# A change to a kernel

A Trainium2 kernel in raw Bass for eight cores. Each change is traced through the code before it is run; then its result is given, and at the end why.

## The inputs

From the reference program:

~~~python
D_MODEL = 1024
BATCH = 8
SEQ = 2048
DEPTH = 2
HEAD_DIM = 64
CONV_CH = D_MODEL // 4
LRU_WIDTH = D_MODEL // 4
LRU_HEADS = LRU_WIDTH // HEAD_DIM
ATT_WIDTH = D_MODEL // 2
ATT_HEADS = ATT_WIDTH // HEAD_DIM
D_MIX = CONV_CH + LRU_WIDTH + ATT_WIDTH
D_IN_PROJ = 2 * CONV_CH + 2 * LRU_WIDTH + 3 * ATT_WIDTH
IN_SPLITS = (CONV_CH, 2 * CONV_CH, 2 * CONV_CH + LRU_WIDTH, 2 * CONV_CH + 2 * LRU_WIDTH,
             2 * CONV_CH + 2 * LRU_WIDTH + ATT_WIDTH, 2 * CONV_CH + 2 * LRU_WIDTH + 2 * ATT_WIDTH)
CONV_KERNEL = 31
LRU_CONV_KERNEL = 4
LRU_C = 8.0
DILATED_PATTERNS = ((128, 1), (512, 4), (2048, 16))
ROPE_THETA = 10000.0
N_MEM = 256
MEM_HEADS = 4
MEM_HEAD_DIM = D_MODEL // MEM_HEADS
D_FF = 2816
FFN_CONV_KERNEL = 3
EPS = 1e-6
def setup_inputs(seed: int = 0) -> dict:
    key = jax.random.key(seed)
    ks = iter(jax.random.split(key, 40))
    L = DEPTH
    f32 = jnp.float32
    def nrm(shape, fan_in):
        return jax.random.normal(next(ks), shape, f32) * (fan_in ** -0.5)
    def gain(shape):
        return 1.0 + 0.05 * jax.random.normal(next(ks), shape, f32)
    def bias(shape):
        return 0.02 * jax.random.normal(next(ks), shape, f32)
    x = jax.random.normal(next(ks), (BATCH, SEQ, D_MODEL), f32)
    mem = jax.random.normal(next(ks), (BATCH, N_MEM, D_MODEL), f32)
    u = jax.random.uniform(next(ks), (L, LRU_WIDTH), f32, 0.9, 0.999)
    a0 = u ** (1.0 / LRU_C)
    lru_lambda = jnp.log(a0) - jnp.log1p(-a0)
    blk = LRU_WIDTH // LRU_HEADS
    return {
        "x": x,
        "mem": mem,
        "g_mix_pre": gain((L, D_MODEL)),
        "w_in": nrm((L, D_MODEL, D_IN_PROJ), D_MODEL),
        "conv_w": nrm((L, CONV_KERNEL, CONV_CH), CONV_KERNEL),
        "conv_b": bias((L, CONV_CH)),
        "conv_ln_g": gain((L, CONV_CH)),
        "conv_ln_b": bias((L, CONV_CH)),
        "lru_conv_w": nrm((L, LRU_CONV_KERNEL, LRU_WIDTH), LRU_CONV_KERNEL),
        "lru_conv_b": bias((L, LRU_WIDTH)),
        "lru_w_a": nrm((L, LRU_HEADS, blk, blk), blk),
        "lru_b_a": bias((L, LRU_WIDTH)),
        "lru_w_i": nrm((L, LRU_HEADS, blk, blk), blk),
        "lru_b_i": bias((L, LRU_WIDTH)),
        "lru_lambda": lru_lambda,
        "w_out": nrm((L, D_MIX, D_MODEL), D_MIX),
        "g_mix_post": gain((L, D_MODEL)),
        "g_mem_pre": gain((L, D_MODEL)),
        "g_mem_kv": gain((L, D_MODEL)),
        "w_mem_q": nrm((L, D_MODEL, D_MODEL), D_MODEL),
        "w_mem_kv": nrm((L, D_MODEL, 2 * D_MODEL), D_MODEL),
        "w_mem_o": nrm((L, D_MODEL, D_MODEL), D_MODEL),
        "g_mem_post": gain((L, D_MODEL)),
        "g_ffn_pre": gain((L, D_MODEL)),
        "w_up": nrm((L, D_MODEL, 2 * D_FF), D_MODEL),
        "ffn_conv_w": nrm((L, FFN_CONV_KERNEL, 2 * D_FF), FFN_CONV_KERNEL),
        "ffn_conv_b": bias((L, 2 * D_FF)),
        "w_down": nrm((L, D_FF, D_MODEL), D_FF),
        "g_ffn_post": gain((L, D_MODEL)),
    }
~~~

## The kernel

This version passes the check below. Parts that the changes do not touch are left out, as marked.

~~~python
import contextlib
import numpy as np
import concourse.bass as bass
import concourse.mybir as mybir
from concourse.bass_utils import run_bass_kernel_spmd
F32 = mybir.dt.float32
BF16 = mybir.dt.bfloat16
AF = mybir.ActivationFunctionType
ALU = mybir.AluOpType
S = 2048
D = 1024
NL = 2
TB = 512
NTB = 4
NMEM = 256
DFF = 2816
NGC = 22
HT = 1024
# ... lines 19 to 24 left out
               ("conv_ln_b", 2), ("lru_conv_w", 8), ("lru_conv_b", 2), ("lru_b_a", 2), ("lru_b_i", 2),
               ("lru_lambda", 2), ("ffn_conv_w", 132), ("ffn_conv_b", 44)]:
    PC[_n] = _o
    _o += _w
NPAR = _o
# ... lines 30 to 36 stand in the diff
    return slice(tb * TB, (tb + 1) * TB)
def hts(h):
    return slice(h * HT, (h + 1) * HT)
class Book:
    def __init__(self, handles, past):
# ... lines 42 to 47 left out
    def hit(self, sem, *events, by=1):
        self.count[sem] += by
        for e in events:
            self.spot[e] = (sem, self.count[sem])
        return self.handles[sem], by
    def due(self, engine, *events):
        args = []
        for e in events:
            if self.past is None:
                continue
            sem, value = self.past.spot[e]
            if self.seen.get((engine, sem), 0) < value:
                self.seen[(engine, sem)] = value
                args.append((self.handles[sem], value))
        return args
    def open_tile(self, tile, banks=1, hold=False, at=None):
        b = self.next_bank if at is None else at
        while at is None and (b % banks or any(b + i in self.held for i in range(banks))):
            b = (b + 1) % 8
        self.next_bank = (b + banks) % 8
        emptied = []
        for i in range(b, b + banks):
            if i in self.in_bank and ("emptied", self.in_bank[i]) not in emptied:
                emptied.append(("emptied", self.in_bank[i]))
            self.in_bank[i] = tile
            if hold:
                self.held[i] = tile
        self.bank_of[tile] = b
        return b, emptied
# ... lines 77 to 80 left out
    def take(self, ring, n, key):
        held = self.rings.setdefault(ring, [])
        i = len(held)
        held.append(key)
        self.slot_of[(ring, key)] = i % n
        return i % n, [held[i - n]] if i >= n else []
    def slot(self, ring, key):
        return (self if self.past is None else self.past).slot_of.get((ring, key), 0)
class Weave:
    def __init__(self):
        self.sides = []
    def add(self, side, delay=0, every=1):
# ... lines 93 to 109 left out
class Weights:
    def __init__(self):
# ... lines 112 to 121 left out
        self.index = {w: n for n, w in enumerate(self.order)}
        self.asked = 0
    def slot(self, w):
        return self.index[w] % 4
def program(nc, bk, wts, dr, sb, psum):
# ... lines 127 to 134 stand in the diff
    G, WD, GT, UU, YFX, FIX = (sb[n] for n in ("G", "WD", "GT", "UU", "YFX", "FIX"))
    YFH = [HH[h].rearrange("p c t -> p (c t)").bitcast(F32).rearrange("p (c t) -> p c t", c=4) for h in range(2)]
    EPSAP, ONEAP = CST[:, 0:1], CST[:, 1:2]
    def par(l, name, i=0):
        c = PC[name] + i
        return PAR[:, l, c:c + 1]
    def pair(b):
        return psum[:, b * TB:b * TB + HT]
    def yf(h, c):
        return YFH[h][:, c, :] if c < 4 else YFX[h][:, c - 4, :]
    def mixed(kc):
        return CA[:, kc, :] if kc < 2 else (BG[:, kc - 2, :] if kc < 4 else QT[:, kc - 4, :])
    def yt(h, c):
        return YT[:, c, :]
    def pe_stat_y(pe, nm):
        tile = ("norm", nm)
        b, emptied = bk.open_tile(tile, 2, hold=True)
        for c in range(8):
            for w in bk.due("pe", ("consts",), ("sq", nm, c), *(emptied if c == 0 else [])):
                pe.wait_ge(*w)
            for tq in range(2):
                mm = pe.matmul(ps[b + tq], MEAN, SQY[:, bk.slot("sqy", (nm, c)), tbs(tq)], start=c == 0, stop=c == 7)
            mm.then_inc(*bk.hit("full", ("sq_used", nm, c), *([("full", tile)] if c == 7 else [])))
            yield
        bk.close_tile(tile)
    def pe_stat_x(pe, nm):
        tile = ("norm", nm)
        b, emptied = bk.open_tile(tile, 2, hold=True)
        for c in range(8):
            for tq in range(2):
                for w in bk.due("pe", ("consts",), ("sq", nm, c, tq), *(emptied if c == 0 else [])):
                    pe.wait_ge(*w)
                pe.matmul(ps[b + tq], MEAN, SQX[:, bk.slot("sqx", (nm, c, tq)), :], start=c == 0, stop=c == 7).then_inc(
                    *bk.hit("full", ("sq_used", nm, c, tq), *([("full", tile)] if c == 7 and tq == 1 else [])))
            yield
        bk.close_tile(tile)
    def act_root(act, nm, width=HT):
        tile = ("norm", nm)
        b = bk.bank(tile)
        slot, prev = bk.take("rs", 2, nm)
        for w in bk.due("act", ("consts",), ("full", tile), *[("rs_used", key) for key in prev]):
            act.wait_ge(*w)
        act.activation(out=RS[:, slot, 0:width], in_=psum[:, b * TB:b * TB + width], func=AF.Ln, bias=EPSAP, scale=1.0).then_inc(
# ... lines 178 to 180 left out
        act.activation(out=RS[:, slot, 0:width], in_=RS[:, slot, 0:width], func=AF.Exp, scale=-0.5).then_inc(
# ... lines 182 to 185 left out
    def act_pre(act, nm):
        l, kind, h = nm
        for c in range(8):
            for tq in range(2):
                slot, prev = bk.take("sqx", 4, (nm, c, tq))
                for w in bk.due("act", x_made(nm, c), *[("sq_used", *key) for key in prev]):
                    act.wait_ge(*w)
                act.activation(out=SQX[:, slot, :], in_=XH[h][:, c, tbs(tq)], func=AF.Square).then_inc(
# ... lines 194 to 205 left out
    def dve_pre(dve, nm):
        l, kind, h = nm
        for c in range(8):
            for w in bk.due("dve", ("rs", nm), x_made(nm, c), *h_free(nm)):
                dve.wait_ge(*w)
            dve.scalar_tensor_tensor(out=HH[h][:, c, :], in0=XH[h][:, c, :], scalar=par(l, "g_" + kind, c),
                                     in1=RS[:, bk.slot("rs", nm), :], op0=ALU.mult, op1=ALU.mult).then_inc(
                *bk.hit("h", ("h", l, kind, c, h), *([("rs_used", nm)] if c == 7 else [])))
            yield
    def dve_post(dve, nm, src):
# ... lines 216 to 223 left out
        for c in range(8):
# ... lines 225 to 228 left out
            dve.tensor_tensor(out=XH[h][:, c, :], in0=XH[h][:, c, :], in1=src(h, c), op=ALU.add).then_inc(
# ... lines 230 to 232 left out
        for _ in side:
            pass
    def pe_proj(pe, tile, w, rhs, events, used=False):
        b, emptied = bk.open_tile(tile)
        s = wts.slot(w)
        for kc in range(8):
            for x in bk.due("pe", *((("w", w), *emptied) if kc == 0 else ()), *events(kc)):
                pe.wait_ge(*x)
            mm = pe.matmul(ps[b], WS[:, s, kc, :], rhs(kc), start=kc == 0, stop=kc == 7)
        mm.then_inc(*bk.hit("full", ("full", tile), *([("w_used", w)] if used else [])))
    def pe_half(pe, tile, w, rhs, events):
        b, emptied = bk.open_tile(tile, 2)
        s = wts.slot(w)
        for tq in range(2):
            for kc in range(8):
                for x in bk.due("pe", *((("w", w), *emptied) if kc + tq == 0 else ()), *events(kc)):
                    pe.wait_ge(*x)
                mm = pe.matmul(ps[b + tq], WS[:, s, kc, :], rhs(kc, tq), start=kc == 0, stop=kc == 7)
        mm.then_inc(*bk.hit("full", ("full", tile), ("w_used", w)))
# ... lines 252 to 258 left out
    def pool_feed(pool, last):
        while wts.asked <= min(last, len(wts.order) - 1):
            n = wts.asked
            w = wts.order[n]
            for x in bk.due("pool", *([("w_used", wts.order[n - 4])] if n >= 4 else [])):
                pool.wait_ge(*x)
            pool.dma_start(out=WS[:, n % 4, :, :], in_=w_source(w)).then_inc(*bk.hit("ws%d" % (n % 4), ("w", w), by=16))
            wts.asked += 1
# ... lines 267 to 274 left out
    def act_y(act, l, kind, h, oc, dst, before):
        tile = ("y", l, kind, h, oc)
        nm = (l, kind, h)
        slot, prev = bk.take("sqy", 2, (nm, oc))
# ... lines 279 to 299 left out
    STEPS_FROM, STEPS, LATE = 5, 85, 35
    def steps_project(n):
        return [n - STEPS_FROM] if n >= STEPS_FROM else []
    def steps_mix(t):
        at = [LATE + (STEPS - LATE) * i // 80 for i in (t, t + 1)]
# ... lines 305 to 325 left out
    def pe_v(pe, l, blk):
        tile = ("v", l, blk)
        h, i = blk // 8, blk % 8
        b, emptied = bk.open_tile(tile)
        for kc in range(8):
            for w in bk.due("pe", *((("wv", l), *emptied) if kc == 0 else ()), ("h", l, "mix_pre", kc, h)):
                pe.wait_ge(*w)
            mm = pe.matmul(ps[b], HH[h][:, kc, 128 * i:128 * i + 128], WV[:, kc, :], start=kc == 0, stop=kc == 7)
        mm.then_inc(*bk.hit("full", ("full", tile)))
# ... lines 335 to 341 left out
        for n, (name, i, tb, _) in enumerate(slots(h)):
# ... lines 343 to 358 left out
    def act_v(act, l, blk):
# ... lines 360 to 362 left out
        act.copy(out=VS[:, blk % 2, :, :].rearrange("p a (c d) -> p a c d", c=3)[:, :, 0:3:2, :],
                 in_=ps[bk.bank(tile)].rearrange("p (a c d) -> p a c d", a=4, c=2)).then_inc(
            *bk.hit("vs", ("v_staged", l, blk), ("emptied", tile)))
    def act_a_gate(act, l, ch, tb):
        tile = ("a_gate", l, ch, tb)
        n = 4 * (tb // 2) + 2 * ch + tb % 2
        before = [("glu", l, *glu_at(n - 2))] if n >= 2 else [("y_used", l - 1, "ffn_post", 1, 7)] if l else []
        for w in bk.due("act", ("full", tile), *before):
            act.wait_ge(*w)
        act.activation(out=SGT[:, tb % 2, :], in_=ps[bk.bank(tile)], func=AF.Sigmoid).then_inc(
            *bk.hit("glu_s", ("glu_s", l, ch, tb), ("emptied", tile)))
    def act_b_x(act, l, ch, tb):
# ... lines 375 to 377 left out
        act.copy(out=BX[:, ch, 4 + tb * TB:4 + (tb + 1) * TB], in_=ps[bk.bank(tile)]).then_inc(
            *bk.hit("bx", ("bx", l, ch, tb), ("emptied", tile)))
    def act_b_gate(act, l, ch, tb):
# ... lines 381 to 383 left out
        act.activation(out=BG[:, ch, tbs(tb)], in_=ps[bk.bank(tile)], func=AF.Gelu_apprx_tanh).then_inc(
            *bk.hit("bg", ("bg", l, ch, tb), ("emptied", tile)))
    def act_diag(act, l, part):
# ... lines 387 to 389 left out
        for n in range(7 * part, min(7 * part + 7, 62)):
            ins = act.activation(out=DGS[:, n // 31, n % 31, :], in_=IDENT, func=AF.Identity, scale=par(l, "conv_w", n))
            if n % 31 == 30:
                ins.then_inc(*bk.hit("diag", ("diag", l, n // 31)))
# ... lines 394 to 397 left out
    def dve_project(dve, weave, l, h):
# ... lines 399 to 404 left out
        for n, (name, i, tb, _) in enumerate(slots(h)):
# ... lines 406 to 408 left out
            if h == 0 and n == 32:
# ... lines 410 to 412 left out
                dve.memset(UPB[:, :, 0:32], 0.0).then_inc(*bk.hit("glu", ("upad", l)))
                dve.memset(BX[:, :, 0:4], 0.0).then_inc(*bk.hit("glu", ("bpad", l)))
            if name == "a_val":
# ... lines 416 to 418 left out
                dve.tensor_tensor(out=UPB[:, i, 32 + tb * TB:32 + (tb + 1) * TB], in0=ps[bk.bank(tile)], in1=SGT[:, tb % 2, :],
                                  op=ALU.mult).then_inc(*bk.hit("glu", ("glu", l, i, tb), ("emptied", tile)))
# ... lines 421 to 428 left out
    def moved(l, h):
        return [("moved", l, h, n) for n in range(8)]
    def dve_rope(dve, l, h, g, tq, qk):
        tb = 2 * h + tq
        n, slot = rotation(h, g, tq, qk)
        for i, (ab, cs) in enumerate(((0, 0), (1, 1), (0, 1), (1, 0))):
# ... lines 435 to 437 left out
            dve.tensor_tensor(out=RT[:, i, :], in0=ps[bk.bank(tile)], in1=CSN[:, tq, cs, :], op=ALU.mult).then_inc(
                *bk.hit("rope", ("rope", l, h, n, i), *([("emptied", tile)] if i >= 2 else [])))
        for ab in range(2):
            before = [("moved", l, h, n - 4)] if n >= 4 else [("h", l, "mix_pre", 7, 1), *stored(l, h)] if h else stored(l, h)
            for w in bk.due("dve", ("rope", l, h, n, 2 * ab + 1), *before):
                dve.wait_ge(*w)
            dve.tensor_tensor(out=STG[h][:, slot, ab, :], in0=RT[:, 2 * ab, :], in1=RT[:, 2 * ab + 1, :],
                              op=(ALU.subtract, ALU.add)[ab]).then_inc(*bk.hit("rot", ("rot", l, h, n, ab)))
    def pool_project(pool, l):
# ... lines 447 to 449 left out
        pool.dma_start(out=WV.rearrange("p k (a c) -> p k a c", a=4), in_=dr["w_in"][l, 16:20].rearrange("a p k c -> p k a c")).then_inc(
            *bk.hit("wv", ("wv", l), by=16))
        pool.dma_start(out=IDENT, in_=dr["ident"]).then_inc(*bk.hit("setup_pool", ("ident", l), by=16))
        for a in range(4):
            pool.dma_start(out=GW[:, a, :], in_=dr["gw"][l, a]).then_inc(*bk.hit("gw", ("gw", l), by=16))
        pool.memset(VS.rearrange("p s a c -> p (s a c)"), 1.0).then_inc(*bk.hit("ones_v", ("ones_v", l)))
        pool_feed(pool, wts.index[("in", l, 1, 4)])
# ... lines 457 to 463 stand in the diff
            if h:
                before = [("rope", l, 0, rotation(0, 1, tq, 1)[0], 3)]
            else:
                before = [("y_used", l - 1, "ffn_post", 0, 7)] if l else []
            for w in bk.due("sp", *before):
                sp.wait_ge(*w)
            for i, name in enumerate(("cos", "sin")):
                sp.dma_start(out=CSN[:, tq, i, :], in_=dr[name][:, tbs(tb)]).then_inc(*bk.hit("csn%d" % tq, ("csn", l, tb), by=16))
        for i, (g, tq) in enumerate([(g, tq) for g in range(2) for tq in range(2)]):
            for qk in range(2):
                n, slot = rotation(h, g, tq, qk)
                for w in bk.due("sp", ("rot", l, h, n, 0), ("rot", l, h, n, 1)):
                    sp.wait_ge(*w)
                for hd in range(4):
                    for ab in range(2):
                        at = 64 * (hd % 2) + 32 * ab
                        sp.dma_start(out=(QT, KT)[qk][at:at + 32, 2 * g + hd // 2, tbs(2 * h + tq)],
                                     in_=STG[h][32 * hd:32 * hd + 32, slot, ab, :]).then_inc(*bk.hit("mv%d" % slot, ("moved", l, h, n), by=16))
# ... lines 482 to 486 left out
                sp.dma_start(out=dr["vd"][:, 128 * blk:128 * blk + 128, :].rearrange("a t c -> t a c"), in_=VS[:, blk % 2, :, :]).then_inc(
# ... lines 488 to 492 left out
    PAIR_UNITS = [(2, g, 0) for g in range(4)] + [(pat, m, i) for m in range(4) for pat in range(2) for i in range(2)]
    UNITS = [(p,) + u for p in range(4) for u in PAIR_UNITS]
    NU = len(UNITS)
    LAST = {20 * p + 7 + 4 * m: (p, m) for p in range(4) for m in range(4)}
    PERIOD = 18
    def unit_parts(u):
        p, pat, m, i = u
        if pat == 2:
            return [(slice(4 * m + j, S, 16), slice(4 * m + j, S, 16)) for j in range(4)]
        if pat == 0:
            i0 = 4 * m + 2 * i
            blk = [slice(128 * n, 128 * n + 128) for n in range(i0 - 1, i0 + 2)]
            return [(blk[1], blk[1]), (blk[2], blk[2]), (blk[1], blk[2])] + ([(blk[0], blk[1])] if i0 else [])
        now = [slice(TB * m + 2 * i + j, TB * (m + 1), 4) for j in range(2)]
        past = [slice(TB * (m - 1) + 2 * i + j, TB * m, 4) for j in range(2)]
# ... lines 508 to 510 left out
    def values_of(u):
        p, pat, m, i = u
        if pat == 0:
            i0 = 4 * m + 2 * i
            c0, c1 = slice(256 * i, 256 * i + 128), slice(256 * i + 128, 256 * i + 256)
            return [(i0, c0), (i0 + 1, c1), (i0, c1), (i0 - 1, c0)][:len(unit_parts(u))]
# ... lines 517 to 528 stand in the diff
        u = UNITS[t]
        p, pat = u[0], u[1]
        tile = ("score", l, t)
        b, emptied = bk.open_tile(tile, 2, at=2 * (t % 2))
        for w in bk.due("pe", *emptied, ("ident", l), ("masks", l), *[("moved", l, h, 4 * (p // 2) + i) for h in range(2) for i in range(4)]):
            pe.wait_ge(*w)
        wd = unit_width(u)
        parts = unit_parts(u)
        for hh in range(2):
            pe.matmul(ps[b + hh][:, 0:wd], IDENT, MSK[:, pat // 2, 0:wd], start=True, stop=False)
        for j, (keys, queries) in enumerate(parts):
            for hh in range(2):
                mm = pe.matmul(ps[b + hh][:, 128 * j:128 * j + 128], KT[rows(hh), p, keys], QT[rows(hh), p, queries], start=False,
                               stop=j == len(parts) - 1)
        mm.then_inc(*bk.hit("full", ("full", tile)))
    def v_block(p, pat, n, hh):
        return VR[:, bk.slot("vr", (p, pat)), n, 64 * hh:64 * hh + 128]
# ... lines 546 to 574 stand in the diff
            if 0 <= k < 16:
                pe_conv(pe, l, tb, k // 8, k % 8)
            if 10 <= k < 14:
                pe_gate(pe, l, tb, k - 10)
            if k == 18:
                pe_ln(pe, l, tb, "mean")
# ... lines 581 to 587 stand in the diff
                pe_values(pe, l, t - 2)
            for k in steps_mix(t):
                pe_beside(pe, l, k)
    def pe_conv(pe, l, tb, ch, part):
        tile = ("conv", l, ch, tb)
        if part == 0:
            b, emptied = bk.open_tile(tile, at=6 + ch)
            for w in bk.due("pe", *emptied, ("diag", l, ch), ("upad", l), ("glu", l, ch, tb)):
                pe.wait_ge(*w)
        for j in range(4 * part, min(4 * part + 4, 31)):
            mm = pe.matmul(ps[6 + ch], DGS[:, ch, j, :], UPB[:, ch, 2 + j + tb * TB:2 + j + (tb + 1) * TB], start=j == 0, stop=j == 30)
        if part == 7:
            mm.then_inc(*bk.hit("full", ("full", tile)))
    def pe_ln(pe, l, tb, kind):
        tile = (kind, l, tb)
        b, emptied = bk.open_tile(tile, at=7)
        for w in bk.due("pe", *emptied, *[(kind + "_in", l, ch, tb) for ch in range(2)]):
            pe.wait_ge(*w)
        for ch in range(2):
            mm = pe.matmul(ps[7], MEAN, SQ[:, 2 * (kind == "norm") + ch, :], start=ch == 0, stop=ch == 1)
        mm.then_inc(*bk.hit("full", ("full", tile)))
    def it_at(it):
        return it % 2, it // 2
    def pe_gate(pe, l, it, n):
        ch, hf = it_at(it)
        a, tq = n // 2, n % 2
        tile = ("lru", l, it, n)
        b, emptied = bk.open_tile(tile, at=6)
        for w in bk.due("pe", *emptied, ("gw", l), ("ub", l, it)):
# ... lines 617 to 623 stand in the diff
                tile = ("score", l, t)
                dst, before = p_tile(l, u)
                for w in bk.due("act", ("full", tile), *before):
# ... lines 627 to 639 stand in the diff
        for w in bk.due("act", ("r_ln", l, p, m)):
            act.wait_ge(*w)
        act.activation(out=R2[:, n % 2, :], in_=R2[:, n % 2, :], func=AF.Exp, scale=-1.0).then_inc(*bk.hit("rinv", ("rinv", l, p, m)))
    def act_beside(act, l, t):
        for tb in range(NTB):
# ... lines 645 to 647 left out
            if k == 20:
                for ch in range(2):
                    for w in bk.due("act", ("centred", l, ch, tb), *([("full", ("norm", l, tb - 1))] if tb else [])):
                        act.wait_ge(*w)
                    act.activation(out=SQ[:, 2 + ch, :], in_=AC[tb % 2][:, ch, :], func=AF.Square).then_inc(*bk.hit("sq", ("norm_in", l, ch, tb)))
# ... lines 653 to 665 left out
    def act_conv(act, l, tb, ch):
        tile = ("conv", l, ch, tb)
        for w in bk.due("act", ("full", tile), *([("cat", l, ch, tb - 2)] if tb >= 2 else [])):
            act.wait_ge(*w)
        act.activation(out=AC[tb % 2][:, ch, :], in_=ps[6 + ch], func=AF.Identity, bias=par(l, "conv_b", ch), scale=1.0).then_inc(
            *bk.hit("conv", ("conv", l, ch, tb), ("emptied", tile)))
        for w in bk.due("act", ("conv", l, ch, tb), *([("full", ("mean", l, tb - 1))] if tb else [])):
            act.wait_ge(*w)
        act.copy(out=SQ[:, ch, :], in_=AC[tb % 2][:, ch, :]).then_inc(*bk.hit("sq", ("mean_in", l, ch, tb)))
    def act_ln_root(act, l, tb):
# ... lines 676 to 678 left out
        act.activation(out=RS[:, tb % 2, 0:TB], in_=ps[7], func=AF.Ln, bias=EPSAP, scale=D / 256.0).then_inc(
# ... lines 680 to 682 left out
        act.activation(out=RS[:, tb % 2, 0:TB], in_=RS[:, tb % 2, 0:TB], func=AF.Exp, scale=-0.5).then_inc(*bk.hit("rs", ("ln_rs", l, tb)))
    def act_silu(act, l, tb, ch):
# ... lines 685 to 687 left out
        act.activation(out=e, in_=AC[tb % 2][:, ch, :], func=AF.Exp, bias=CST[:, 14 + ch:15 + ch], scale=CST[:, 12 + ch:13 + ch]).then_inc(
# ... lines 689 to 691 left out
        act.activation(out=e, in_=e, func=AF.Ln, bias=ONEAP, scale=1.0).then_inc(*bk.hit("silu", ("silu_l", l, ch, tb)))
        for w in bk.due("act", ("silu_l", l, ch, tb)):
            act.wait_ge(*w)
        act.activation(out=e, in_=e, func=AF.Exp, scale=-1.0).then_inc(*bk.hit("silu", ("silu", l, ch, tb)))
# ... lines 696 to 703 left out
    def act_gate(act, l, it, n):
# ... lines 705 to 709 left out
        act.activation(out=(T1, T3)[a][:, tbs(tq)], in_=ps[6], func=AF.Exp, bias=CST[:, 8 + 2 * a + ch:9 + 2 * a + ch], scale=-1.0).then_inc(
            *bk.hit("gate", ("gate_e", l, it, a), ("emptied", tile)))
    def act_decay(act, l, it, n):
# ... lines 713 to 727 left out
        else:
            for w in bk.due("act", ("a2", l, it)):
                act.wait_ge(*w)
            act.activation(out=T1, in_=T1, func=AF.Ln, bias=ONEAP, scale=-1.0).then_inc(*bk.hit("beta", ("b_ln", l, it)))
            for w in bk.due("act", ("b_ln", l, it)):
# ... lines 733 to 739 stand in the diff
                tile = ("o", l, p, m)
                for w in bk.due("dve", ("full", tile), *([("rinv", l, (n - 2) // 4, (n - 2) % 4)] if n >= 2 else moved(l, 1))):
# ... lines 742 to 757 stand in the diff
        dve.tensor_scalar(out=CST[:, 6:8], in0=CST[:, 4:6], scalar1=-16.0, scalar2=None, op0=ALU.mult, op1=ALU.bypass)
        for at, name in ((8, "lru_b_a"), (10, "lru_b_i"), (12, "conv_ln_g"), (14, "conv_ln_b")):
            dve.tensor_scalar(out=CST[:, at:at + 2], in0=PAR[:, l, PC[name]:PC[name] + 2], scalar1=-1.0, scalar2=None, op0=ALU.mult, op1=ALU.bypass)
        dve.tensor_scalar(out=CST[:, 4:6], in0=CST[:, 4:6], scalar1=-8.0, scalar2=None, op0=ALU.mult, op1=ALU.bypass).then_inc(
            *bk.hit("lamv", ("lam", l)))
    def dve_beside(dve, l, t):
        for tb in range(NTB):
            k = t - PERIOD * tb
            if k == 19:
                for ch in range(2):
                    for w in bk.due("dve", ("full", ("mean", l, tb)), ("conv", l, ch, tb), ("mean_in", l, ch, tb)):
                        dve.wait_ge(*w)
                    dve.scalar_tensor_tensor(out=AC[tb % 2][:, ch, :], in0=ps[7], scalar=-D / 256.0, in1=AC[tb % 2][:, ch, :], op0=ALU.mult,
                                             op1=ALU.add).then_inc(*bk.hit("ln", ("centred", l, ch, tb), *([("emptied", ("mean", l, tb))] if ch else [])))
            if k == 24:
                for ch in range(2):
                    for w in bk.due("dve", ("ln_rs", l, tb), ("centred", l, ch, tb)):
                        dve.wait_ge(*w)
                    dve.tensor_tensor(out=AC[tb % 2][:, ch, :], in0=AC[tb % 2][:, ch, :], in1=RS[:, tb % 2, 0:TB], op=ALU.mult).then_inc(
                        *bk.hit("ln", ("scaled", l, ch, tb)))
            if k == 27:
                for ch in range(2):
                    for w in bk.due("dve", ("silu", l, ch, tb), ("scaled", l, ch, tb)):
                        dve.wait_ge(*w)
                    dve.tensor_scalar(out=AC[tb % 2][:, ch, :], in0=AC[tb % 2][:, ch, :], scalar1=par(l, "conv_ln_g", ch),
                                      scalar2=par(l, "conv_ln_b", ch), op0=ALU.mult, op1=ALU.add).then_inc(*bk.hit("ln", ("z", l, ch, tb)))
                for ch in range(2):
                    for w in bk.due("dve", ("z", l, ch, tb), ("full", ("v", l, 15))):
                        dve.wait_ge(*w)
                    dve.tensor_tensor(out=CA[:, ch, tbs(tb)], in0=AC[tb % 2][:, ch, :], in1=RS[:, ch, TB:HT], op=ALU.mult).then_inc(
                        *bk.hit("ln", ("cat", l, ch, tb)))
# ... lines 789 to 794 left out
    def dve_tap(dve, l, it, j):
        ch, hf = it_at(it)
        src = BX[:, ch, 1 + j + HT * hf:1 + j + HT * hf + HT]
        if j == 0:
            for w in bk.due("dve", ("bpad", l), *[("bx", l, ch, tb) for tb in range(2 * hf + 2)], *([("ub", l, it - 1), ("iu", l, it - 1)] if it else stored(l, 1))):
                dve.wait_ge(*w)
            dve.tensor_scalar(out=U, in0=src, scalar1=par(l, "lru_conv_w", 4 * ch), scalar2=par(l, "lru_conv_b", ch),
                              op0=ALU.mult, op1=ALU.add).then_inc(*bk.hit("u", ("u", l, it, 0)))
        else:
            for w in bk.due("dve", ("u", l, it, j - 1)):
                dve.wait_ge(*w)
            dve.scalar_tensor_tensor(out=U, in0=src, scalar=par(l, "lru_conv_w", 4 * ch + j), in1=U, op0=ALU.mult, op1=ALU.add).then_inc(
                *bk.hit("u", ("u", l, it, j)))
    def dve_recur(dve, l, it, n):
# ... lines 809 to 813 left out
        elif n == 1:
# ... lines 815 to 819 left out
            dve.tensor_tensor_scan(out=T1, data0=T2, data1=T3, initial=CST[:, 16 + ch:17 + ch] if hf else 0.0, op0=ALU.mult, op1=ALU.add).then_inc(
# ... lines 821 to 823 left out
                dve.wait_ge(*w)
            if hf == 0:
                dve.tensor_copy(out=CST[:, 16 + ch:17 + ch], in_=T1[:, HT - 1:HT]).then_inc(*bk.hit("lru", ("carry", l, it)))
            dve.tensor_tensor(out=BG[:, ch, hts(hf)], in0=T1, in1=BG[:, ch, hts(hf)], op=ALU.mult).then_inc(*bk.hit("lru", ("lru_out", l, it)))
# ... lines 828 to 834 stand in the diff
            if n == 2:
                before += [("full", ("a_val", l, 1, 3))]
            for w in bk.due("sp", *before):
                sp.wait_ge(*w)
            src = dr["vd"][p]
            if pat == 0:
                src = src.rearrange("(j k) c -> k j c", k=128)
            elif pat == 1:
                src = src.rearrange("(m k r) c -> k m r c", m=4, k=128)
            else:
                src = src.rearrange("(k r) c -> k r c", k=128)
            dst = VR[:, slot, :, :]
            sp.dma_start(out=dst.rearrange("p (m r) c -> p m r c", m=4) if pat == 1 else dst, in_=src).then_inc(
                *bk.hit("vr%d" % slot, ("v_in", l, p, pat), by=16))
        done = [[("full", ("conv", l, 1, 3)), ("u", l, 3, 3), ("full", ("lru", l, 3, 3)), ("cat", l, 1, 2)], [("lru_out", l, 3)]]
# ... lines 850 to 855 left out
        for w in bk.due("sp", ("attn", l, 3, 3), ("cat", l, 1, 3)):
# ... lines 857 to 862 left out
    def pe_kv_stat(pe, l):
        nm = (l, "kv", 0)
        b, emptied = bk.open_tile(("norm", nm), hold=True)
        for c in range(8):
            for w in bk.due("pe", ("sq", nm, c), *(emptied if c == 0 else [])):
                pe.wait_ge(*w)
            mm = pe.matmul(ps[b][:, 0:NMEM], MEAN, SQX[:, bk.slot("sqx", (nm, c)), 0:NMEM], start=c == 0, stop=c == 7)
            mm.then_inc(*bk.hit("full", ("sq_used", nm, c), *([("full", ("norm", nm))] if c == 7 else [])))
# ... lines 871 to 874 left out
    def pe_kv(pe, weave, l):
        for oc in range(8):
# ... lines 877 to 879 left out
            for kc in range(8):
                for w in bk.due("pe", ("w", w_), *emptied, ("memn", l, kc)):
                    pe.wait_ge(*w)
                mm = pe.matmul(ps[b][:, 0:NMEM], WS[:, wts.slot(w_), kc, :], MN[:, kc, :], start=kc == 0, stop=kc == 7)
            mm.then_inc(*bk.hit("full", ("full", tile), ("w_used", w_)))
            weave.tick()
        for n in range(8):
# ... lines 887 to 891 left out
            for mt in range(2):
                for kc in range(8):
                    mm = pe.matmul(ps[b][:, 128 * mt:128 * mt + 128], MN[:, kc, 128 * mt:128 * mt + 128], WS[:, wts.slot(w_), kc, :],
                                   start=kc == 0, stop=kc == 7)
            mm.then_inc(*bk.hit("full", ("full", tile), ("w_used", w_)))
# ... lines 897 to 910 left out
    def pe_cross_scores(pe, l, u):
        hd, tb = u
        for mt in range(2):
            tile = ("cs", l, u, mt)
            b, emptied = bk.open_tile(tile)
            for dc in range(2):
                for w in bk.due("pe", *emptied, ("km", l, 2 * hd + dc), ("qm", l, 2 * hd + dc, tb)):
                    pe.wait_ge(*w)
                mm = pe.matmul(ps[b], KM[:, 2 * hd + dc, 128 * mt:128 * mt + 128], QM[:, 2 * hd + dc, tbs(tb)], start=dc == 0, stop=dc == 1)
            mm.then_inc(*bk.hit("full", ("full", tile)))
    def pe_cross_values(pe, l, u):
# ... lines 922 to 924 left out
        b, emptied = bk.open_tile(tile)
        for mt in range(2):
            for w in bk.due("pe", *emptied, ("pm", l, u, mt)):
                pe.wait_ge(*w)
            mm = pe.matmul(ps[b], MEAN, PM[:, (i + mt) % 4, :], start=mt == 0, stop=mt == 1)
        mm.then_inc(*bk.hit("full", ("full", tile)))
        for dc in range(2):
            tile = ("co", l, u, dc)
            b, emptied = bk.open_tile(tile)
            for mt in range(2):
                for w in bk.due("pe", *emptied, *[("vm", l, n) for n in range(8)]):
                    pe.wait_ge(*w)
                mm = pe.matmul(ps[b], VM[:, mt, 256 * hd + 128 * dc:256 * hd + 128 * dc + 128], PM[:, (i + mt) % 4, :],
                               start=mt == 0, stop=mt == 1)
            mm.then_inc(*bk.hit("full", ("full", tile)))
# ... lines 940 to 944 left out
    def act_kv_norm(act, l):
        nm = (l, "kv", 0)
        for c in range(8):
            slot, prev = bk.take("sqx", 4, (nm, c))
            for w in bk.due("act", ("memx", l), *[("sq_used", *key) for key in prev]):
                act.wait_ge(*w)
            act.activation(out=SQX[:, slot, 0:NMEM], in_=MT[:, c, :], func=AF.Square).then_inc(*bk.hit("sq", ("sq", nm, c)))
# ... lines 952 to 975 left out
                                                                                    ("emptied", tile)))
# ... lines 977 to 1025 left out
        for gc, which in UP:
# ... lines 1027 to 1029 left out
    def pe_down(pe, weave, l, h):
        at = {}
        for n, (oc, part) in enumerate(DOWN):
# ... lines 1033 to 1036 left out
            for tq in range(2):
                for i in range(HG):
# ... lines 1039 to 1041 left out
                    mm = pe.matmul(ps[b + tq], WD[:, n % 3, i, :], G[:, gc, tbs(tq)], start=gc == 0, stop=gc == NGC - 1)
            mm.then_inc(*bk.hit("full", ("wd_used", l, n), *([("full", tile)] if part else [])))
# ... lines 1044 to 1046 left out
        for gc, which in UP:
# ... lines 1048 to 1074 left out
        for gc, which in UP:
# ... lines 1076 to 1117 left out
        before = []
# ... lines 1119 to 1139 left out
    with nc.Block() as block:
        @block.tensor
        def _(pe):
# ... lines 1143 to 1181 left out
        def _(act):
# ... lines 1183 to 1220 left out
        def _(dve):
# ... lines 1222 to 1252 left out
        def _(pool):
# ... lines 1254 to 1259 left out
        def _(sp):
# ... lines 1261 to 1278 left out
def sbuf_map(nc):
    base = -(-nc.sbuf_base // 64) * 64
    t = {}
    def put(name, shape, dtype, offset):
        n = int(np.prod(shape[1:])) * (4 if dtype == F32 else 2)
        t[name] = nc.alloc_sbuf_tensor_at(name, shape, dtype, offset=offset)[:]
        return offset + n
# ... lines 1286 to 1288 left out
    ha = put("XB", [128, 8, HT], F32, xb)
    o = put("HA", [128, 8, HT], BF16, ha)
# ... lines 1291 to 1296 left out
    put("MSK", [128, 2, TB], BF16, o)
    o = put("SQX", [128, 4, TB], BF16, o)
# ... lines 1299 to 1303 left out
    o = put("AC0", [128, 2, TB], F32, o)
    put("UB", [128, HT], BF16, o)
    put("STG0", [128, 4, 2, TB], BF16, xa)
    o = xb
# ... lines 1308 to 1314 stand in the diff
    o = put("QT", [128, 4, S], BF16, o)
# ... lines 1316 to 1322 stand in the diff
    o = put("GW", [128, 4, 128], BF16, o)
    put("STG1", [128, 4, 2, TB], BF16, o)
    o = put("OS", [128, 2, 2, TB], F32, o)
# ... lines 1326 to 1332 stand in the diff
    o = put("MT", [128, 8, NMEM], F32, o)
    put("DN", [128, 2, TB], F32, o)
    o = put("MN", [128, 8, NMEM], BF16, o)
    o = put("KM", [128, 8, NMEM], BF16, o)
# ... lines 1337 to 1346 left out
def build_once(past):
    nc = bass.Bass("TRN2", target_bir_lowering=False)
    dr = {}
    for name, shape in (("xT", [D, S]), ("memT", [D, NMEM]), ("par", [NL, 128, NPAR]), ("w_in", [NL, W_IN_EXT // 128, 128, 8, 128]),
                        ("gw", [NL, 4, 128, 128]), ("w_out", [NL, 8, 128, 8, 128]), ("w_mq", [NL, 8, 128, 8, 128]),
                        ("w_mkv", [NL, 16, 128, 8, 128]), ("w_mo", [NL, 8, 128, 8, 128]), ("w_up", [NL, 2 * NGC, 128, 8, 128]),
                        ("w_dn", [NL, 8, 128, NGC, 128]), ("cos", [128, S]), ("sin", [128, S]), ("msk", [128, 2 * TB]),
                        ("ident", [128, 128])):
        dr[name] = nc.dram_tensor(name, shape, F32, kind="ExternalInput").ap()
    dr["vd"] = nc.dram_tensor("vd", [4, S, 192], BF16).ap()
    dr["xd"] = nc.dram_tensor("xd", [2, 8, 128, HT], F32).ap()
    dr["outT"] = nc.dram_tensor("outT", [D, S], F32, kind="ExternalOutput").ap()
    with contextlib.ExitStack() as es:
        sb = sbuf_map(nc)
        psum = es.enter_context(nc.psum_tensor("psum", [128, 8 * TB], F32))
        handles = {s: es.enter_context(nc.semaphore("s_" + s)) for s in SEMAPHORES}
        bk = Book(handles, past)
        program(nc, bk, Weights(), dr, sb, psum)
    return nc, bk
def build():
    _, past = build_once(None)
    nc, _ = build_once(past)
# ... lines 1369 to 1383 left out
def _prep_shared(inp):
    f = lambda a: np.ascontiguousarray(np.asarray(a, dtype=np.float32))
    w_in = f(inp["w_in"])
    cols = list(range(1024))
# ... lines 1388 to 1412 left out
        for hh in range(2):
# ... lines 1414 to 1439 left out
~~~

## The check

Each version is built for the chip and then run in the instruction-level simulator with its race detector on. The run must end, and the outputs must be finite and agree with the reference within bounds. A version can fail by a data race, a semaphore race, a deadlock, NaN or inf, wrong values, a read of memory that it has not written, or a refusal by the build. The simulator fills memory that was never written with NaN and refuses most reads of bytes that still belong to an earlier tile.

## Change 1, to the kernel above

~~~diff
--- before.py
+++ after.py
@@ -30,7 +30,7 @@
 W_IN_EXT = 2560
 SEMAPHORES = ["setup_sp", "setup_pool", "masks", "xin0", "xin1", "xst0", "xst1", "xre0", "xre1", "consts", "full", "sq", "rs", "h", "x",
               "y", "ynorm", "ws0", "ws1", "ws2", "ws3", "wv", "gw", "csn0", "csn1", "ones_v", "rope", "rot", "mv0", "mv1", "mv2", "mv3", "vs", "vd0", "vd1",
-              "vr0", "vr1", "vr2", "vr3", "vr4", "pexp", "o_out", "rinv", "attn", "diag", "glu_s", "glu", "conv", "ln", "silu",
+              "vr0", "vr1", "vr2", "vr3", "pexp", "far", "o_out", "o_sum", "rinv", "attn", "diag", "glu_s", "glu", "conv", "ln", "silu",
               "bx", "bg", "lam", "lamv", "u", "ub", "gate", "decay", "beta", "lru", "memx", "memn", "km", "vm", "qm", "pm",
               "den", "om", "ug", "halo", "tap", "gelu", "fix", "g", "wd0", "wd1", "wd2", "out"]
 def tbs(tb):
@@ -127,8 +127,8 @@
     ps = [psum[:, b * TB:(b + 1) * TB] for b in range(8)]
     XH, HH, PAR, MSK, MEAN, IDENT, CST = (sb[n] for n in ("XH", "HH", "PAR", "MSK", "MEAN", "IDENT", "CST"))
     SQY, SQX, RS, WS = (sb[n] for n in ("SQY", "SQX", "RS", "WS"))
-    WV, VS, GW, CSN, RT, QT, KT, VR, PP, P2, OS, R2, CA = (
-        sb[n] for n in ("WV", "VS", "GW", "CSN", "RT", "QT", "KT", "VR", "PP", "P2", "OS", "R2", "CA"))
+    WV, VS, GW, CSN, RT, QT, KT, VR, PP, FAR, OS, R2, CA = (
+        sb[n] for n in ("WV", "VS", "GW", "CSN", "RT", "QT", "KT", "VR", "PP", "FAR", "OS", "R2", "CA"))
     UPB, STG, DGS, SGT, AC, BG, BX, UB, U, T1, T2, T3 = (sb[n] for n in ("UPB", "STG", "DGS", "SGT", "AC", "BG", "BX", "UB", "U", "T1", "T2", "T3"))
     SQ = SQY.rearrange("p a t -> p (a t)").rearrange("p (a t) -> p a t", a=4)
     YT, QM, MT, MN, KM, VM, PM, DN = (sb[n] for n in ("YT", "QM", "MT", "MN", "KM", "VM", "PM", "DN"))
@@ -457,7 +457,8 @@
         for w in bk.due("pool", ("sq_used", (l, "mix_pre", 1), 7, 1)):
             pool.wait_ge(*w)
         pool.dma_start(out=MSK.rearrange("p a t -> p (a t)"), in_=dr["msk"]).then_inc(*bk.hit("masks", ("masks", l), by=16))
-        pool_feed(pool, wts.index[("in", l, 1, 1)])
+        pool_feed(pool, wts.index[("in", l, 1, 1)] + 4)
+        pool_mix(pool, l)
     def sp_project(sp, l, h):
         for tq in range(2):
             tb = 2 * h + tq
@@ -517,12 +518,8 @@
         r = [2 * i, 2 * i + 1]
         return [(4 * (m - d) + j, slice(j, TB, 4)) for d in range(2) for j in r][:len(unit_parts(u))]
     def p_tile(l, u):
-        p, pat, m, i = u
-        if pat == 2:
-            return P2[:, m, :, :], [("p2_used", l, p - 1)] if p else []
-        near = [v for v in UNITS if v[1] != 2]
-        n = near.index(u)
-        return PP[:, n % 4, :, :], [("pv_done", l, near[n - 4])] if n >= 4 else []
+        n = UNITS.index(u)
+        return PP[:, n % 4, :, :], [("pv_done", l, UNITS[n - 4])] if n >= 4 else []
     def rows(hh):
         return slice(64 * hh, 64 * hh + 64)
     def pe_scores(pe, l, t):
@@ -546,29 +543,23 @@
     def pe_values(pe, l, t):
         u = UNITS[t]
         p, pat, m, i = u
+        src, _ = p_tile(l, u)
         if pat == 2:
-            return
-        tile = ("o", l, p, m)
-        if pat == 0 and i == 0:
-            b, emptied = bk.open_tile(tile, 2, at=4)
-            for w in bk.due("pe", *emptied, ("v_in", l, p, 2), *[("pexp", l, v) for v in range(20 * p, 20 * p + 4)]):
-                pe.wait_ge(*w)
-            for r in range(16):
-                for hh in range(2):
-                    mm = pe.matmul(ps[4 + hh][:, r:TB:16], v_block(p, 2, r, hh), P2[:, r // 4, hh, 128 * (r % 4) + 32 * m:128 * (r % 4) + 32 * m + 32],
-                                   start=r == 0, stop=False)
-            if m == 3:
-                mm.then_inc(*bk.hit("full", ("p2_used", l, p), ("v_used", l, p, 2)))
-        for w in bk.due("pe", ("v_in", l, p, pat), ("pexp", l, t)):
+            tile = ("far", l, p, m)
+        else:
+            tile = ("o", l, p, m)
+        opened = pat == 2 or (pat == 0 and i == 0)
+        emptied = bk.open_tile(tile, 2, at=4)[1] if opened else []
+        for w in bk.due("pe", *emptied, ("v_in", l, p, pat), ("pexp", l, t)):
             pe.wait_ge(*w)
-        src, _ = p_tile(l, u)
-        parts = values_of(u)
+        parts = [(4 * m + j, slice(128 * j, 128 * j + 128)) for j in range(4)] if pat == 2 else values_of(u)
+        last = pat == 2 or t in LAST
         for j, (n, cols) in enumerate(parts):
             for hh in range(2):
-                mm = pe.matmul(ps[4 + hh][:, cols], v_block(p, pat, n, hh), src[:, hh, 128 * j:128 * j + 128], start=False,
-                               stop=t in LAST and j == len(parts) - 1)
-        mm.then_inc(*bk.hit("full", ("pv_done", l, u), *([("full", tile)] if t in LAST else []),
-                            *([("v_used", l, p, pat)] if m == 3 and i == 1 else [])))
+                mm = pe.matmul(ps[4 + hh][:, cols], v_block(p, pat, n, hh), src[:, hh, 128 * j:128 * j + 128], start=opened and j == 0,
+                               stop=last and j == len(parts) - 1)
+        mm.then_inc(*bk.hit("full", ("pv_done", l, u), *([("full", tile)] if last else []),
+                            *([("v_used", l, p, pat)] if m == 3 and (pat == 2 or i == 1) else [])))
     def pe_beside(pe, l, t):
         for tb in range(NTB):
             k = t - PERIOD * tb
@@ -581,7 +572,7 @@
             if k == 22:
                 pe_ln(pe, l, tb, "norm")
     def pe_mix(pe, l):
-        for t in range(NU + 5):
+        for t in range(NU + 6):
             if t < NU:
                 pe_scores(pe, l, t)
             if 2 <= t < NU + 2:
@@ -617,7 +608,7 @@
             pe.wait_ge(*w)
         pe.matmul(ps[6], GW[:, 2 * a + ch, :], UB[:, tbs(tq)], start=True, stop=True).then_inc(*bk.hit("full", ("full", tile)))
     def act_mix(act, l):
-        for t in range(NU + 5):
+        for t in range(NU + 6):
             if t < NU:
                 u = UNITS[t]
                 wd = unit_width(u)
@@ -627,13 +618,13 @@
                     act.wait_ge(*w)
                 act.activation(out=dst[:, :, 0:wd], in_=pair(bk.bank(tile)).rearrange("p (a t) -> p a t", a=2)[:, :, 0:wd], func=AF.Exp,
                                scale=0.125).then_inc(*bk.hit("pexp", ("pexp", l, t), ("emptied", tile)))
-            if t - 3 in LAST:
-                act_den(act, l, *LAST[t - 3])
+            if t - 4 in LAST:
+                act_den(act, l, *LAST[t - 4])
             for k in steps_mix(t):
                 act_beside(act, l, k)
     def act_den(act, l, p, m):
         n = 4 * p + m
-        for w in bk.due("act", ("o_out", l, p, m), *([("attn", l, (n - 2) // 4, (n - 2) % 4)] if n >= 2 else [])):
+        for w in bk.due("act", ("o_sum", l, p, m), *([("attn", l, (n - 2) // 4, (n - 2) % 4)] if n >= 2 else [])):
             act.wait_ge(*w)
         act.activation(out=R2[0:64, n % 2, :], in_=OS[64:128, n % 2, 0, :], func=AF.Ln)
         act.activation(out=R2[64:128, n % 2, :], in_=OS[0:64, n % 2, 1, :], func=AF.Ln).then_inc(*bk.hit("rinv", ("r_ln", l, p, m)))
@@ -733,7 +724,9 @@
                 act.wait_ge(*w)
             act.activation(out=T1, in_=T1, func=AF.Exp, scale=0.5).then_inc(*bk.hit("beta", ("beta", l, it)))
     def dve_mix(dve, l):
-        for t in range(NU + 5):
+        for t in range(NU + 6):
+            if 2 <= t < NU + 2 and UNITS[t - 2][1] == 2:
+                dve_far(dve, l, UNITS[t - 2][0], UNITS[t - 2][2])
             if t - 2 in LAST:
                 p, m = LAST[t - 2]
                 n = 4 * p + m
@@ -742,16 +735,32 @@
                     dve.wait_ge(*w)
                 dve.tensor_copy(out=OS[:, n % 2, :, :].rearrange("p a t -> p (a t)"), in_=pair(4)).then_inc(
                     *bk.hit("o_out", ("o_out", l, p, m), ("emptied", tile)))
-            if t - 4 in LAST:
-                p, m = LAST[t - 4]
+            if t - 6 in LAST:
+                p, m = LAST[t - 6]
                 n = 4 * p + m
-                for w in bk.due("dve", ("rinv", l, p, m), ("o_out", l, p, m)):
+                for w in bk.due("dve", ("rinv", l, p, m), ("o_sum", l, p, m)):
                     dve.wait_ge(*w)
                 for hh in range(2):
                     ins = dve.tensor_tensor(out=QT[rows(hh), p, tbs(m)], in0=OS[rows(hh), n % 2, hh, :], in1=R2[rows(hh), n % 2, :], op=ALU.mult)
                 ins.then_inc(*bk.hit("attn", ("attn", l, p, m)))
             for k in steps_mix(t):
                 dve_beside(dve, l, k)
+    def dve_far(dve, l, p, g):
+        tile = ("far", l, p, g)
+        for w in bk.due("dve", ("full", tile), *([("o_sum", l, p - 1, 3)] if p else [])):
+            dve.wait_ge(*w)
+        for hh in range(2):
+            ins = dve.tensor_copy(out=FAR[hh][:, 4 * g:4 * g + 4, :].rearrange("p r i -> p (r i)"), in_=ps[4 + hh])
+        ins.then_inc(*bk.hit("far", ("far_out", l, p, g), ("emptied", tile)))
+    def pool_mix(pool, l):
+        for p in range(4):
+            for m in range(4):
+                for w in bk.due("pool", ("o_out", l, p, m), *[("far_out", l, p, g) for g in range(4)]):
+                    pool.wait_ge(*w)
+                for hh in range(2):
+                    o = OS[:, m % 2, hh, :].rearrange("p (i r) -> p r i", r=16)
+                    ins = pool.tensor_tensor(out=o, in0=o, in1=FAR[hh][:, :, 32 * m:32 * m + 32], op=ALU.add)
+                ins.then_inc(*bk.hit("o_sum", ("o_sum", l, p, m)))
     def dve_lambda(dve, l):
         for w in bk.due("dve", ("lam_l", l)):
             dve.wait_ge(*w)
@@ -828,7 +837,7 @@
     def sp_mix(sp, l):
         for n in range(12):
             p, pat = n // 3, (2, 0, 1)[n % 3]
-            slot, prev = bk.take("vr", 5, (p, pat)) if l == 0 else (bk.slot("vr", (p, pat)), [((n - 5) // 3, (2, 0, 1)[(n - 5) % 3])] if n >= 5 else [])
+            slot, prev = bk.take("vr", 4, (p, pat)) if l == 0 else (bk.slot("vr", (p, pat)), [((n - 4) // 3, (2, 0, 1)[(n - 4) % 3])] if n >= 4 else [])
             before = [("v_used", l, *key) for key in prev]
             if n == 0:
                 before += [("v_out", l, blk) for blk in range(14, 16)] + [("full", ("a_val", l, 1, 1))]
@@ -1308,7 +1317,8 @@
     for name in ("U", "T1", "T2", "T3"):
         o = put(name, [128, HT], F32, o)
     put("DGS", [128, 2, 31, 128], BF16, o)
-    put("VR", [128, 5, 16, 192], BF16, ha)
+    o = put("VR", [128, 4, 16, 192], BF16, ha)
+    put("FAR1", [128, 16, 128], F32, o)
     put("WV", [128, 8, TB], BF16, z)
     o = put("CA", [128, 2, S], BF16, z)
     o = put("BG", [128, 2, S], BF16, o)
@@ -1316,7 +1326,7 @@
     o = put("KT", [128, 4, S], BF16, o)
     put("PP", [128, 4, 2, TB], BF16, o)
     o = put("CSN", [128, 2, 2, TB], F32, o)
-    put("P2", [128, 4, 2, TB], BF16, o)
+    put("FAR0", [128, 16, 128], F32, o)
     o = put("RT", [128, 4, TB], F32, o)
     o = put("VS", [128, 2, 4, 192], BF16, o)
     o = put("IDENT", [128, 128], BF16, o)
@@ -1326,7 +1336,7 @@
     put("SGT", [128, 2, TB], F32, o)
     o = put("R2", [128, 2, TB], F32, o)
     o = put("AC1", [128, 2, TB], F32, o)
-    t["AC"], t["STG"] = [t["AC0"], t["AC1"]], [t["STG0"], t["STG1"]]
+    t["AC"], t["FAR"], t["STG"] = [t["AC0"], t["AC1"]], [t["FAR0"], t["FAR1"]], [t["STG0"], t["STG1"]]
     o = put("QM", [128, 8, S], BF16, z)
     o = put("YT", [128, 8, HT], F32, o)
     put("PM", [128, 4, TB], BF16, o)
~~~

### Trace

1. Hunks in order.
 - `SEMAPHORES`: `vr4` goes; `far` and `o_sum` come.
 - Names: `P2` goes, `FAR` comes.
 - `pool_project`: feed limit `+ 4`, then `pool_mix(pool, l)`.
 - `p_tile`: one ring of four `PP` slots for all 80 units.
 - `pe_values`: far units (`pat == 2`) get their own tile in banks 4 and 5; near tiles open at `pat == 0 and i == 0`.
 - `pe_mix`, `act_mix`, `dve_mix`: `NU + 6` trips; `act_den` at `t - 4`, normalise at `t - 6`.
 - `act_den` and the normalise wait on `o_sum`.
 - New `dve_far` (PSUM 4/5 to `FAR`) and `pool_mix` (`OS += FAR`).
 - `sp_mix`: `VR` ring 5 to 4. Map: `VR` shrinks; `FAR1` behind it; `FAR0` where `P2` was.

2. Map, in bytes per partition. `VR` is 4*16*192*2 = 24576, so `FAR1` (16*128*4 = 8192) covers ha+24576 to ha+32768. Old `VR` ended at ha+30720. `HA` takes 16384 from ha; the lines that follow it are left out. If the other half's `HH` buffer stands next, `FAR1` ends exactly with it, over its chunks 4 to 7. `FAR0` is 8192, the size of `P2` and of `RT` ([128,4,512] F32), which shares its offset. The total does not grow.

3. Is `FAR1` written while projections still read the second `HH`? `dve_far` waits `("full", tile)` of a far tile, produced by PE after all its projection matmuls. The Trainium skill's PSUM page says MATMULs start and complete in program order, so those reads are over. The later overwrites, by `dve_pre` of half 1 and then by `yf(1, c)`, follow the output projection of half 1, which needs `QT` for m = 2 and 3, hence `("attn", l, 3, 3)`; that waits `o_sum`, past Pool's last `FAR` read.

4. `FAR0` over `RT`: `RT` is written and read only by DVE in `dve_rope`, and `dve_far` is on DVE too, after the projection, on a strict FIFO queue. In layer 1 `RT` is rewritten after layer 0's normalise on DVE, which waited `o_sum`. Both directions are ordered.

5. `PP` shares its offset with `CSN`. Far units now write `PP` at t = 0; before, `PP` was first written at t = 4. Can ACT's exp at t = 0 overtake a `CSN` read? The scores at t = 0 wait `ident`, `masks`, `moved` 0 to 3 and the emptied tiles. The old kernel wrote `P2`, over `RT`, from ACT at this same t = 0 behind the same waits, and `RT`'s last reader is the `rot` add, later in DVE order than every `CSN` read. An order that protected that add also protects the earlier `CSN` reads, and the old version was race-free. The emptied chain lies partly in omitted lines, yet the new requirement is the weaker one.

6. `PP` ring: n equals t. Unit 4 waits `pv_done` of unit 0; every unit now records `pv_done`, far ones included. PE handles unit t-4 in trip t-2, ahead of ACT's trip t. No cycle.

7. Banks 4 and 5, first trips: far g = 0 in PE trip 2, drained by `dve_far` in DVE trip 2; far g = 1 in PE trip 3 waits `emptied`. Near m = 0 (unit 4, PE trip 6) waits far g = 3, drained in DVE trip 5. `("o", p, 3)` ends at unit 20p+19, copied in DVE trip 20p+21; unit 20p+20 opens in PE trip 20p+22. DVE trip 20p+22 does `dve_far`, which waits `("o_sum", l, p - 1, 3)` in its own numbering; Pool needs only `o_out` from one DVE trip before. Each wait points to earlier work.

8. Accumulation bits. Far: `start=opened and j == 0` on columns 0:128, then three blocks with start False. The first clears the whole bank, so the other blocks overwrite. Near: unit i = 0 starts on `c0`; `c1` and 256:512 find clear bits and overwrite; later parts add. Output M is 128, so all quadrants are covered.

9. Values. Far group g, part j has queries `slice(4*m + j, S, 16)`, so column i of row r = 4g+j is token 16i + r. Pool views `OS` as `(i r) -> r i`: token 512m + 16i + r is global index 32m + i of residue r, matching `FAR[hh][:, :, 32 * m:32 * m + 32]`, shapes [128,16,32] on both sides. `v_block(p, 2, 4m+j, hh)` picks keys k*16+r. Numerator and denominator are both summed before `act_den`.

10. Are Pool's operands legal? `OS` and `FAR` are SBUF F32; no PSUM. In place, the same partition stays in the same core, so the skill's caution about different Q7 cores does not bite. Only the hh = 1 add carries the increment; the two adds use the same partitions, each core works in order, and the queue is strict FIFO.

11. `OS` reuse: `m % 2` equals `n % 2`. `o_out` of n waits `rinv` of n-2, which follows `r_ln`, which follows `o_sum`. The normalise of n-2 is at trip LAST+6, the overwrite at LAST+10 or later, both DVE. `o_out` for n < 2 still waits `moved(l, 1)` for `STG1`.

12. `FAR` reuse over p: the wait of step 7 covers all of Pool's reads of the previous p. Pool reads after four `far_out` events and `o_out`.

13. Tail: LAST ends at 79; 79+6 = 85 is the last of 86 trips. The printed `steps_mix` line gives 88 for both i = 85 and i = 86, so the added trip brings no step if those are its limits.

14. Pool: the feed to index+4 waits at most `w_used` of `("in", l, 1, 1)`, a projection weight, so Pool reaches `pool_mix` once projection ends. What mixing needs from Pool (masks, `IDENT`, `GW`) is issued earlier.

15. `VR` ring of 4: n = 3 lands in slot 3 after the n = 2 wait on `a_val`. n = 4 waits (0,2), used at unit 3; n = 5 waits (0,0), done at unit 17 and needed at unit 26. Layer 1 keeps the slots, since it looks them up with `bk.slot`. `("v_used", l, p, 2)` is recorded at m == 3.

16. Weighing: no fault found. The riskiest access is the early `PP` write over `CSN`, closed by DVE order together with step 5; next is `FAR1` over the second `HH`, closed by `("full", tile)`. What remains is omitted lines naming `P2` or `p2_used`, and the layout behind `HA`. The forecast is that it passes.

Verdict before the run: it passes the check (chance of passing: 82 in 100).

### Result

The version failed with a data race.

~~~text
RaceCondition: Single-core race (core 0)
WRITE(OS_80) without proper synchronization with prior op READ(OS_80) which is DVE instruction #176, but this WRITE is only synchronized with DVE instructions through #175.
Prior Instruction I-16984 : DVE TensorTensor out=[dt.bfloat16@QT_70_set:[[8192, 64], [1, 512]]] in=[dt.float32@OS_80_set:[[2048, 64], [1, 512]], dt.float32@R2_82_set:[[1024, 64], [1, 512]]] op=AluOpType.mult 
Current Instruction I-16987 : DVE TensorCopy out=[dt.float32@OS_80_set:[[2048, 128], [1, 1024]]] in=[dt.float32@psum_set+2048:[[4096, 128], [1, 1024]]]  update:S[s_o_out]++1
~~~

## Trying a fix

The message sets DVE's OS copy, the current write (I-16987), against a normalise read of the same OS slot (#176, I-16984), while the write's waits cover DVE only through #175. The copy of n waits `full` and `rinv` of n-2. Through `full`, PE's `emptied` wait covers the `o_out` copy of n-1, at DVE trip LAST(n-1)+2. Within a pair, LAST grows by 4. At `t - 4` the normalise of n-2 ran in trip LAST(n)-4, before that copy in LAST(n)-2, so it was covered. `t - 6` puts it in trip LAST(n)-2, behind that copy. Step 11 took queue order for enough. The copy must wait for `attn` of n-2, for every m of 2 or 3. Waiting there keeps the later normalise; `attn` already follows `rinv`, hence ACT's and Pool's reads.

~~~diff
--- before.py
+++ after.py
@@ -732,5 +732,5 @@
                 n = 4 * p + m
                 tile = ("o", l, p, m)
-                for w in bk.due("dve", ("full", tile), *([("rinv", l, (n - 2) // 4, (n - 2) % 4)] if n >= 2 else moved(l, 1))):
+                for w in bk.due("dve", ("full", tile), *([("attn", l, (n - 2) // 4, (n - 2) % 4)] if n >= 2 else moved(l, 1))):
                     dve.wait_ge(*w)
                 dve.tensor_copy(out=OS[:, n % 2, :, :].rearrange("p a t -> p (a t)"), in_=pair(4)).then_inc(
~~~

The second multiply of n-2 raises `attn` at least four trips before the copy of n, so the wait covers both multiplies and cannot deadlock. No buffer or semaphore is added. `rinv` is still waited for before those multiplies, which keeps ACT's reads and Pool's adds ordered. The risk is a second fault hidden behind this first stop: later pairs, the `FAR` reuse, layer 1 and the left-out lines that follow the mixing had not yet been reached. A pass is likely. Chance of passing: 80 in 100.

The patched version passed the check.

The pass confirms that waiting for `attn` closes this race and that nothing further shows in either layer; the patched version was not run on a chip. It orders the reported pair with a real semaphore wait. For m of 0 or 1 the wait adds nothing needed, since other waits already cover the read. Every part of the change stays.

## Why change 1 failed

The message shows that the checker did not take place in the queue as ordering this DVE write after the DVE read; the waits that reached the write had to cover the read. It does not object to every such pair: `dve_lambda` reads `CST[:, 4:6]` and later rewrites it with no wait between, and that passes.

The wait on `rinv` could not help: the normalise had itself waited for that event, so `due` finds it in `seen` and emits nothing. Before the change the read was protected by accident, through waits meant for the copy of n-1 and its tile.

On a chip, the Trainium skill's Vector engine page gives a model: the copy writes from quadrant 0 after an output from quadrant 2, so it is held until earlier Vector instructions finish. By it only the checker objects (not run).

The trace in hindsight. Step 11 went wrong: "The normalise of n-2 is at trip LAST+6, the overwrite at LAST+10 or later, both DVE." Issue order was taken as completion order on DVE. It also credited "`o_out` of n waits `rinv` of n-2", an event that precedes the read to be protected.

Putting `t - 2` and `t - 6` side by side, with LAST 7, 11, 15, would have shown the copy of n = 1 and the normalise of n = 0 in the same trip, 13, copy first. `act_den`'s wait on `attn` of n-2 protects `R2` and comes too late for the next `OS` copy.

Step 4 closes on the same ground, "a strict FIFO queue", for `RT` under `FAR0`; the patched version has that overlap unchanged, so the result stands, not the reason. Step 16 named the wrong access as riskiest.

To carry over. When a change shifts one stage of a software pipeline by some trips, list for each reused slot the semaphore chain from the last read to the next write, even on one engine, and drop every wait whose event precedes that read. A wait that `due` skips adds nothing to what the earlier wait on that semaphore already ordered.
